# A change to a kernel

A Trainium2 kernel in Tile. Each change is traced through the code before it is run; then its result is given, and at the end why.

## The inputs

From the reference program:

~~~python
D_MODEL = 1024
BATCH = 1
SEQ = 1024
DEPTH = 2
DEC_BATCH = 8
DEC_SEQ = 16
PAST_LEN = 128
CHUNK = 64
N_LAYERS_A = DEPTH // 2
N_LAYERS_B = DEPTH - N_LAYERS_A
HEAD_DIM = 64
N_HEADS = D_MODEL // HEAD_DIM
N_KV_HEADS = 4
GROUP = N_HEADS // N_KV_HEADS
WINDOW_A = 128
LEFT_CHUNKS_A = WINDOW_A // CHUNK
LEFT_CHUNKS_B = 8
WINDOW_B = LEFT_CHUNKS_B * CHUNK
MAX_REL = 128
N_REL = 2 * MAX_REL + 1
D_FF = 4 * D_MODEL
EPS = 1e-6
NEG = -1e30
kernel_name = "yoco_chunk_stream_encoder_step"
_drawn_inputs = setup_inputs
def setup_inputs(seed: int = 0) -> dict:
    key = jax.random.key(seed)
    ks = jax.random.split(key, 24)
    nrm = lambda k, shape, scale: jax.random.normal(k, shape, jnp.float32) * scale
    len_a = min(WINDOW_A, PAST_LEN)
    len_b = min(WINDOW_B, PAST_LEN)
    qkv_w = (N_HEADS + 2 * N_KV_HEADS) * HEAD_DIM
    return {
        "x_prompt": nrm(ks[0], (BATCH, SEQ, D_MODEL), 1.0),
        "x_sample": nrm(ks[1], (DEC_BATCH, DEC_SEQ, D_MODEL), 1.0),
        "cache_k_a": nrm(ks[2], (N_LAYERS_A, DEC_BATCH, len_a, N_KV_HEADS, HEAD_DIM), 1.0),
        "cache_v_a": nrm(ks[3], (N_LAYERS_A, DEC_BATCH, len_a, N_KV_HEADS, HEAD_DIM), 1.0),
        "cache_k_b": nrm(ks[4], (DEC_BATCH, len_b, N_KV_HEADS, HEAD_DIM), 1.0),
        "cache_v_b": nrm(ks[5], (DEC_BATCH, len_b, N_KV_HEADS, HEAD_DIM), 1.0),
        "g_attn": 1.0 + nrm(ks[6], (DEPTH, D_MODEL), 0.05),
        "g_mlp": 1.0 + nrm(ks[7], (DEPTH, D_MODEL), 0.05),
        "w_qkv_a": nrm(ks[8], (N_LAYERS_A, D_MODEL, qkv_w), D_MODEL ** -0.5),
        "g_q_a": 1.0 + nrm(ks[9], (N_LAYERS_A, HEAD_DIM), 0.05),
        "g_k_a": 1.0 + nrm(ks[10], (N_LAYERS_A, HEAD_DIM), 0.05),
        "sink_a": nrm(ks[11], (N_LAYERS_A, N_HEADS), 0.5),
        "w_o_a": nrm(ks[12], (N_LAYERS_A, N_HEADS * HEAD_DIM, D_MODEL), (N_HEADS * HEAD_DIM) ** -0.5),
        "g_kv": 1.0 + nrm(ks[13], (D_MODEL,), 0.05),
        "w_kv": nrm(ks[14], (D_MODEL, 2 * N_KV_HEADS * HEAD_DIM), D_MODEL ** -0.5),
        "g_k_b": 1.0 + nrm(ks[15], (HEAD_DIM,), 0.05),
        "w_q_b": nrm(ks[16], (N_LAYERS_B, D_MODEL, N_HEADS * HEAD_DIM), D_MODEL ** -0.5),
        "g_q_b": 1.0 + nrm(ks[17], (N_LAYERS_B, HEAD_DIM), 0.05),
        "rel_bias_b": nrm(ks[18], (N_LAYERS_B, N_HEADS, N_REL), 0.5),
        "w_o_b": nrm(ks[19], (N_LAYERS_B, N_HEADS * HEAD_DIM, D_MODEL), (N_HEADS * HEAD_DIM) ** -0.5),
        "w_up": nrm(ks[20], (DEPTH, D_MODEL, D_FF), D_MODEL ** -0.5),
        "w_down": nrm(ks[21], (DEPTH, D_FF, D_MODEL), D_FF ** -0.5),
    }
def setup_inputs(seed=0):
    import zlib
    import numpy as np
    out = dict(_drawn_inputs(seed))
    spreads = {}
    factors = {'g_q_a': 4.268, 'g_q_b': 8.0, 'sink_a': 7.199}
    for name, (base, spread) in spreads.items():
        noise = np.random.default_rng([zlib.crc32(name.encode()), seed]).standard_normal(out[name].shape)
        drawn = base * np.exp(spread * noise) if base else spread * noise
        out[name] = __import__('jax').numpy.asarray(drawn.astype(out[name].dtype))
    for name, factor in factors.items():
        out[name] = (out[name] * factor).astype(out[name].dtype)
    return out
~~~

## The kernel

This version passes the check below. Parts that the changes do not touch are left out, as marked.

~~~python
from contextlib import ExitStack, nullcontext
import numpy as np
import concourse.bass as bass
import concourse.tile as tile
from concourse import mybir
F32 = mybir.dt.float32
F32R = mybir.dt.float32r
AF = mybir.ActivationFunctionType
ALU = mybir.AluOpType
AX = mybir.AxisListType
PE = mybir.EngineType.PE
P = 128
D = 1024
KC = D // P
NT = 8
# ... lines 16 to 22 left out
FB = 256
# ... lines 24 to 43 left out
)
NEG_H = ((4, 6), (6, 12, 1))
RAW_AT = ((7, 8, 9, 10, 0, 6, 4, 3), (3, 9, 5, 4, 8, 6, 10, 7))
EPS = 1e-6
BIG = 1e30
NREL = 257
SLOPES = [float(np.float32(2.0) ** np.float32(-8.0 * h / H)) for h in range(1, H + 1)]
C_BA = 0
C_SA = 256
C_SL = 544
C_SL2 = 560
C_ISL = 576
C_SLS = 592
C_W = 596
def shape_constants():
    c = np.zeros((P, C_W), np.float32)
    q = np.arange(P)[:, None]
    k = np.arange(2 * P)[None, :]
    ba = np.abs(q + P - k).astype(np.float32)
    ba[:64, 192:256] = BIG
    ba[64:, 0:64] = BIG
    c[:, C_BA : C_BA + 256] = ba
    sa = np.full((P, 288), BIG, np.float32)
    i = np.arange(16)
    for hh in range(4):
        for b in range(2):
            r = slice(hh * 32 + b * 16, hh * 32 + b * 16 + 16)
            sa[r, b * P : (b + 1) * P] = P + i[:, None] - np.arange(P)[None, :]
            sa[r, 256 + b * 16 : 256 + b * 16 + 16] = np.abs(i[:, None] - i[None, :])
    c[:, C_SA : C_SA + 288] = sa
    s = np.array(SLOPES, np.float32)
    c[:, C_SL : C_SL + H] = s
    c[:, C_SL2 : C_SL2 + H] = s * s / HD
    c[:, C_ISL : C_ISL + H] = 1.0 / s
    c[:, C_SLS : C_SLS + KV] = s.reshape(KV, G).T[np.arange(P) // 32]
    return c
def halves(t):
    return [t[:, 0:4], t[:, 4:8]]
class Build:
    def __init__(self, tc, ins, outs):
        self.tc = tc
        self.nc = tc.nc
        self.ins = ins
        self.outs = outs
# ... lines 88 to 93 stand in the diff
            pools[tag] = st.enter_context(
                self.tc.tile_pool(
                    name=f"ps_{name}_{tag}", bufs=bufs, space=bass.MemoryType.PSUM,
                    reuse_waits="tile",
                )
            )
        self.roles = {r: (pools[t], t) for r, t in roles.items()}
    def pool(self, st, name, bufs=1, side=None):
        return st.enter_context(
            self.tc.tile_pool(name=name, bufs=bufs, side=side, reuse_waits="tile")
        )
    def pad(self, st, name, n, side=None):
        self.pool(st, name, side=side).tile([P, n], F32, tag="pad", name="pad")
    def split(self, hi, lo, src, hi_eng="act", lo_eng="dve"):
        nc = self.nc
        if hi_eng == "act":
            a = nc.scalar.copy(hi, src)
        elif hi_eng == "pool":
            a = nc.gpsimd.tensor_copy(hi, src)
        else:
            a = nc.vector.tensor_copy(hi, src)
        e = nc.vector if lo_eng == "dve" else nc.gpsimd
        return a, e.tensor_tensor(lo, src, hi.bitcast(F32), ALU.subtract)
    def raw(self, shape):
        self.nraw += 1
        pool, tag = self.raws[self.nraw % len(self.raws)]
        return pool.tile(shape, F32, tag=tag, name=tag, bufs=2)
    def load_block(self, dst, w, n0, g, ks=range(0, KC, 2), act=False):
        nc = self.nc
        wr = w.rearrange("(k p) n -> p k n", p=P)
        for k0 in ks:
            raw = self.raw([P, 2, 512])
            nc.sync.dma_start(raw, wr[:, k0 : k0 + 2, n0 : n0 + 512])
            split = lambda k0=k0, raw=raw: self.split_g(
                dst[:, 0, k0 : k0 + 2, :], dst[:, 1, k0 : k0 + 2, :], raw, g, k0, act
            )
            if self.later is None:
                split()
            else:
                self.later.append(split)
    def load_wo(self, dst, w, half, ks):
        for k in ks:
            raw = self.raw([P, D])
            r0 = (half * 4 + k) * P
            self.nc.sync.dma_start(raw, w[r0 : r0 + P, :])
            def split(k=k, raw=raw, paced=self.later is not None):
                a, _ = self.split(dst[:, 0, k, :], dst[:, 1, k, :], raw)
# ... lines 141 to 154 left out
    def split_g(self, hi, lo, raw, g, k0, act):
        nc = self.nc
        for k in range(raw.shape[1]):
            s = self.gcol[:, g * KC + k0 + k : g * KC + k0 + k + 1]
            if "g" in self.engs and not act:
                nc.gpsimd.tensor_scalar(hi[:, k], raw[:, k], s, 1.0, ALU.mult, ALU.mult)
            else:
                z = nc.scalar.activation(hi[:, k], raw[:, k], AF.Copy, scale=s)
                if act:
                    self.behind(self.lp, z)
            nc.vector.scalar_tensor_tensor(
                lo[:, k], raw[:, k], s, hi[:, k].bitcast(F32), ALU.mult, ALU.subtract
            )
    def wslot(self, kc=KC, n=512):
        self.nw += 1
        return self.wa[(self.nw + 1) % 2].tile([P, 2, kc, n], F32R, tag="w", name="w")
    def stats(self, small, junk, x, t):
        nc = self.nc
        ssq = small.tile([P, 1], F32, tag="xssq", name="xssq")
        nc.scalar.activation(junk, x, AF.Square, accum_out=ssq)
        nc.vector.tensor_scalar(self.vx[:, t : t + 1], ssq, 1.0 / D, EPS, ALU.mult, ALU.add)
# ... lines 176 to 190 left out
    def q_stage1(self, work, small, ps, t, nb, fold):
# ... lines 192 to 194 left out
        qr = work.tile([P, 8, HD], F32, tag="qr", name="qr", bufs=self.qrb)
# ... lines 196 to 233 left out
    def kv_stage1(self, work, small, ps, t, gk, gq8, gkq8, vst, v8, kout, vout):
        nc = self.nc
        ps3 = ps[:, 0:256].rearrange("p (h d) -> p h d", d=HD)
        kw = work.tile([P, 2, KV, HD], F32, tag="kw", name="kw")
# ... lines 238 to 262 left out
        return self.k_stack(work, kn, gq8 if kout is not None else gkq8)
    def k_stack(self, work, kn, gq8):
        nc = self.nc
        ks = work.tile([P, KV, HD], F32, tag="ks", name="ks")
# ... lines 267 to 294 left out
    def load_halves(self, layer, half, t, a, b, e=None):
# ... lines 296 to 323 left out
    def score_a(self, apool, small, t, j, qT, probs):
        nc = self.nc
        t0 = max(0, t - 1)
        W = (t - t0 + 1) * P
# ... lines 328 to 332 left out
        for i2 in range(0, G, 2):
            s = self.psum("s", [P, 2, 256], "ps_s")
            for i in range(i2, i2 + 2):
                for v in range(2):
                    mv = self.KT[:, t0 : t + 1, j, v, :]
# ... lines 338 to 374 left out
    def score_b(self, apool, small, t, j, qT, probs):
        nc = self.nc
        t0 = max(0, t - 4)
        nk = t - t0 + 1
# ... lines 379 to 389 left out
        for i2 in range(0, G, 2):
# ... lines 391 to 396 left out
            for i in range(len(sf)):
                mm(sf[i], i2 + i, t0, nf)
            sn2 = self.psum("s", [P, 2, 256], "ps_sn")
            sn = [sn2[:, 0, 0:near], sn2[:, 1, 0:near]]
            for i in range(2):
                mm(sn[i], i2 + i, t0 + nf, nk - nf)
# ... lines 403 to 438 left out
    def score_w(self, apool, small, t, j, qT, probs):
        nc = self.nc
        t0 = max(0, t - 4)
        nk = t - t0 + 1
# ... lines 443 to 447 left out
        for i2 in range(0, G, 2):
            sl = [self.psum("s", [P, 512], "ps_s")[:, 0:W] for _ in range(2)]
            for i in range(2):
                for v in range(2):
                    nc.tensor.matmul(
                        sl[i], qT[:, i2 + i, :], self.KT[:, t0 : t0 + nk, j, v, :],
# ... lines 454 to 498 left out
        kb = up.tile([P, 288], F32R, tag="kb", name="kb")
# ... lines 500 to 544 left out
            )
            li = self.sink_norm(small, nm, self.ssink[:, j : j + 1], l, 1)
        else:
            nc.vector.tensor_tensor_reduce(s, s, bias, 1.0, BIG, ALU.add, ALU.min, mn)
            nc.scalar.activation(p, s, AF.Exp, bias=mn, scale=-1.0, accum_out=l)
            li = small.tile([P, 1], F32, tag="sli", name="sli")
            self.mark = nc.vector.reciprocal(li, l)
        nc.scalar.activation(p[:, 0:256], p[:, 0:256], AF.Copy, scale=li)
        nc.scalar.activation(pn[:, bp * 32 : bp * 32 + 32], p[:, 256:288], AF.Copy, scale=li)
        yield
        pt2 = self.psum("u", [P, 3, P], "ps_utp")
        nc.tensor.transpose(pt2[:, 0, :], p[:, 0:128], self.ident)
        nc.tensor.transpose(pt2[:, 1, :], p[:, 128:256], self.ident)
        nc.tensor.transpose(pt2[:, 2, :], pn, self.ident)
        pts = up.tile([P, 3, P], F32, tag="pts", name="pts")
        nc.scalar.copy(pts, pt2)
        yield
        po = self.psum("u", [64, 2, 2, 32], "ps_uo")
        pof = po.rearrange("p a b q -> p (a b q)")
        nc.tensor.matmul(pof, vc[:, 0, :], pts[:, 0, :], start=True, stop=False)
        nc.tensor.matmul(pof, vc[:, 1, :], pts[:, 1, :], start=False, stop=False)
        nc.tensor.matmul(pof, v8[:, j * HD : j * HD + HD], pts[:, 2, :], start=False, stop=True)
        so = up.tile([P, 2, 32], F32, tag="so", name="so")
        for par in range(2):
            nc.scalar.copy(so[par * 64 : par * 64 + 64], po[:, :, par, :])
        nc.sync.dma_start(
            self.oTd[layer][j // 2][ST][:, 0, 2 * (j % 2) : 2 * (j % 2) + 2, bp * 32 : bp * 32 + 32], so
        )
    def load_gvec(self, pool, g, tag, mul=None):
        t = pool.tile([P, HD], F32, tag=tag, name=tag)
        self.nc.sync.dma_start(t, g.partition_broadcast(P))
        if mul is not None:
            self.nc.vector.tensor_scalar(t, t, mul, None, ALU.mult)
        return t
    def x_in(self, t):
        return self.xp_in[t * P : (t + 1) * P, :] if t < NT else self.xs_in
    def norm(self, small, junk, x):
        nc = self.nc
        ssq = small.tile([P, 1], F32, tag="mssq", name="mssq")
        nc.scalar.activation(junk, x, AF.Square, accum_out=ssq)
        ms = small.tile([P, 1], F32, tag="mms", name="mms")
        nc.vector.tensor_scalar(ms, ssq, 1.0 / D, EPS, ALU.mult, ALU.add)
        rs = small.tile([P, 1], F32, tag="mrs", name="mrs")
        nc.gpsimd.tensor_tensor(rs, ms, self.mhalf[:, 0:1], ALU.pow)
        return nc.vector.scalar_tensor_tensor(x, x, rs, self.gb, ALU.mult, ALU.mult)
# ... lines 590 to 596 stand in the diff
            lo, hi = slice(0, 512), slice(512, 1024)
            def O(t, z):
                if t in self.kept:
                    xs[t] = self.kept[t]
                    return
                if len(xs) % 5 < 2:
                    xs[t] = self.rawp.tile([P, D], F32, tag="raw", name="x")
                else:
                    xs[t] = work.tile([P, D], F32, tag="x", name="x", bufs=3)
                nc.sync.dma_start(xs[t], self.xd[t])
                if t in self.wo_done:
                    return
                with self.tc.high_priority(WO_PRIO) if len(osp) < 2 else nullcontext():
                    load_o(t, z)
            def load_o(t, z):
                o = work.tile([P, 4, P], F32, tag=f"o{z}", name="o")
                oh = work.tile([P, 4, P], F32R, tag=f"oh{z}", name="oh")
                ol = work.tile([P, 4, P], F32R, tag=f"ol{z}", name="ol")
                self.last = oh.bitcast(F32)
                self.load_halves(layer, 1, t, o, lambda: self.last, nc.vector)
                self.split(oh, ol, o)
                osp[t] = oh, ol
            def M(t):
                x = xs[t]
                for n in range(2) if t not in self.wo_done else ():
                    nn = slice(n * 512, n * 512 + 512)
                    ps = self.psum("m", [P, 512], "ps_wo")
                    self.wo_proj(ps, *osp[t], wo, nn)
                    nc.vector.tensor_tensor(x[:, nn], ps, x[:, nn], ALU.add)
# ... lines 626 to 632 stand in the diff
                    nc.tensor.transpose(ps[:, k, :], src[:, k * P : (k + 1) * P], self.ident)
                self.split(dst[0][:, d, c], dst[1][:, d, c], ps)
            def S(i):
                x1, x2 = xs[i], xs[i + NT // 2]
                s = self.sums() if i else self.sums0
                tt = nc.gpsimd.tensor_tensor
                tt(s[0], x2[:, lo], x2[:, hi], ALU.add)
                tt(s[1], s[0], x1[:, lo], ALU.subtract)
                tt(s[2], x1[:, lo], x2[:, lo], ALU.subtract)
                tt(s[3], x1[:, hi], s[1], ALU.subtract)
                return [x1[:, lo], x1[:, hi], x2[:, hi], *s]
            def T(i, src):
                c = slice(i * P, i * P + P)
                for p in (0, 1, 2, 3, 4, 5, 6):
                    turn(src[p], sx[p], c, slice(0, 4))
# ... lines 648 to 659 stand in the diff
                for f in pend:
                    f()
                pend = []
                if t == ST:
                    def sample():
                        for h in range(2):
                            turn(xs[ST][:, h * 512 : h * 512 + 512], x8, slice(0, P), slice(4 * h, 4 * h + 4))
                    pend.append(sample)
                elif (t + 4) % NT in ready:
                    i = t % 4
                    T(i, S(i))
            for f in pend:
                f()
    def combos(self, a11, a12, a21, a22, s):
        tt = self.nc.vector.tensor_tensor
        tt(s[0], a21, a22, ALU.add)
        tt(s[1], s[0], a11, ALU.subtract)
        tt(s[3], a12, s[1], ALU.subtract)
        tt(s[2], a11, a21, ALU.subtract)
    def mm3(self, ps, ah, al, bh, bl, first, last):
        mm = self.nc.tensor.matmul
        a = mm(ps, ah, bh, start=first, stop=False, skip_group_check=True)
        mm(ps, ah, bl, start=False, stop=False, skip_group_check=True)
        return a, mm(ps, al, bh, start=False, stop=last, skip_group_check=True)
    def behind(self, a, b):
        self.tc.add_manual_dep(b.ins, a.ins.name, AFTER, reason="order")
    def follow(self, a, b):
        if self.pe is not None:
            self.behind(self.pe, a)
        self.pe = b
    def up_pools(self, st, layer):
        sx = [None] * 8
        for p in (6, 2, 3, 5, 7, 4, 1, 0):
            pool = self.pool(st, f"h{p}_{layer}", side="right")
            shape = [P, KC, P] if p == 7 else [P, 4, NT // 2 * P]
            sx[p] = [pool.tile(shape, F32R, tag=f"sx{v}", name="sx") for v in range(2)]
        qp = self.pool(st, f"uq{layer}", side="right")
        rp = self.pool(st, f"ur{layer}", side="right")
        return sx[:7], sx[7], (qp, rp)
    def up_raw(self, layer, pools, b):
        rp = pools[1]
        wu = self.ins["w_up"][layer].rearrange("(h k p) n -> h p k n", h=2, p=P)
        raw = []
        for h in range(2):
            r = rp.tile([P, 4, FB], F32, tag="r", name="ru", bufs=3)
            self.nc.sync.dma_start(r, wu[h, :, :, b * FB : (b + 1) * FB])
            raw.append(r)
        return raw
    def mlp_up(self, layer, sx, x8, rp, raw0):
        nc = self.nc
        tt = nc.vector.tensor_tensor
        with ExitStack() as st:
            self.psum_pools(
# ... lines 713 to 720 stand in the diff
            hp = self.pool(st, f"uh{layer}")
            def weights(b):
                raw = self.up_raw(layer, rp, b) if b else raw0
                quad = []
                for h in range(2):
                    q = [
                        take(f"q{b % 2}{v}") if h else rp[0].tile([P, 4, FB], F32R, tag=f"q{v}", name="wq")
                        for v in range(2)
                    ]
                    self.split(q[0], q[1], raw[h])
                    quad.append(q)
                b11, b12 = raw[0][:, :, 0:P], raw[0][:, :, P:FB]
                b21, b22 = raw[1][:, :, 0:P], raw[1][:, :, P:FB]
                t = b11, b22, b12, b21
                tt(t[0], b12, b11, ALU.subtract)
                tt(t[2], b22, b12, ALU.subtract)
                tt(t[1], b22, t[0], ALU.subtract)
                tt(t[3], b21, t[1], ALU.subtract)
                ts = [None] * 4
                for n in (1, 2, 0, 3):
                    w = take(f"t{b % 2}{n}")
                    self.split(w[:, 0], w[:, 1], t[n])
                    ts[n] = w[:, 0], w[:, 1]
                q = lambda h, n: [quad[h][v][:, :, n * P : n * P + P] for v in range(2)]
                return quad, [q(0, 0), q(1, 0), q(1, 1), ts[3], ts[0], ts[1], ts[2]]
            def act(t, src):
                a = nc.scalar.activation(t, src, AF.Relu)
                nc.scalar.activation(t, t, AF.Square)
                return a
            def sample(eh, quad):
                s8 = self.psum("s", [P, FB], "ps_s8")
                z = []
                for h in range(2):
                    for k in range(4):
                        kk = h * 4 + k
                        z.append(self.mm3(
                            s8, x8[0][:, kk], x8[1][:, kk], quad[h][0][:, k], quad[h][1][:, k],
                            kk == 0, kk == KC - 1,
                        ))
                self.follow(z[0][0], z[-1][1])
                self.marks = []
                for h in range(2):
                    self.marks.append(act(eh[h][:, 0:P], s8[:, h * P : h * P + P]))
            def turn(eh):
                t8 = self.psum("t", [P, 2, P], "ps_t8")
# ... lines 766 to 811 left out
            def wtile(tag):
                return home[tag].tile([P, 4, FB] if tag[0] == "q" else [P, 2, 4, P], F32R, tag=tag, name="w")
            new = {t: wtile(t) for tags in groups for t in tags}
# ... lines 815 to 883 left out
    def mlp_down(self, layer, out):
# ... lines 885 to 887 left out
        with ExitStack() as st:
            self.psum_pools(st, f"dn{layer}", dict(z=(2, 1), c=(6, 1)), dict(c="c"))
            kinds = dict(
                a=([P, 2, 4, 3 * P], F32R), w=([P, 2, 4, 512], F32R), r=([P, 4, 512], F32),
                s=([P, 4, 512], F32), x=([P, D], F32),
# ... lines 893 to 970 left out
            def split_w(n):
                if n < total:
                    w = ws[n] = take(f"w{n % 2}")
                    low[n].append(self.split(w[:, 0], w[:, 1], src.pop(n))[1])
            def split_h(n):
                if n < total:
                    a = aa[n]
                    low[n] = [self.split(a[:, 0], a[:, 1], a[:, 1].bitcast(F32))[1]]
            low, total_of = {}, {}
            banks = None
# ... lines 981 to 1017 left out
            self.behind(self.marks[-1], low[0][1])
            for z in (*low[0], total_of.get(1)):
# ... lines 1020 to 1022 left out
            for n, (s, p, g, first, final, reads, _) in enumerate(seq):
# ... lines 1024 to 1032 left out
                for z in low.get(n + 1, ()):
                    chain(z)
                if first:
                    banks = [self.psum("c", [P, 512], "ps_c") for _ in range(3)]
# ... lines 1037 to 1047 left out
                for i in range(3):
# ... lines 1049 to 1051 left out
                    z = [
                        self.mm3(
                            banks[i], a[:, 0, k, c], a[:, 1, k, c], w[:, 0, k], w[:, 1, k],
# ... lines 1055 to 1059 left out
                    for o, v in reads:
                        if o in adds:
                            nc.scalar.activation(adds[o][i], banks[i], AF.Copy, scale=float(v))
# ... lines 1063 to 1068 left out
                        if opened[o] is not None and o != HELD:
                            nc.scalar.activation(x, banks[i], AF.Copy, scale=float(v))
# ... lines 1071 to 1073 left out
                        chain(tt(x, x, banks[i], ALU.add if v > 0 else ALU.subtract))
# ... lines 1075 to 1127 left out
    def prep_gains(self):
        nc, I = self.nc, self.ins
        with ExitStack() as st:
            self.psum_pools(st, "pg", dict(m=(1, 1)), dict(m="m"))
# ... lines 1132 to 1149 left out
    def run(self):
# ... lines 1151 to 1157 left out
        self.order = list(range(NT)) + [ST]
        self.out_order = [0, 1, ST] + list(range(2, NT))
        with ExitStack() as top:
            cp = self.pool(top, "const")
            self.pad(top, "edge", 104, "right")
            dp = top.enter_context(tc.tile_pool(name="dram", bufs=1, space=bass.MemoryType.DRAM))
            self.dp = dp
            def const(shape, name):
                return cp.tile(shape, F32, tag=name, name=name)
            eye = cp.tile([P, P], F32, tag="eye", name="eye")
            nc.sync.dma_start(eye, I["eye"])
            self.identr = cp.tile([P, P], F32R, tag="identr", name="identr")
            nc.vector.tensor_copy(self.identr, eye)
            self.ident = self.identr.bitcast(F32)
            self.mhalf = const([P, 8], "mhalf")
            nc.vector.memset(self.mhalf, -0.5)
            self.gcol = const([P, 5 * KC], "gcol")
            self.vx = const([P, NTILE], "vx")
            self.ex = const([P, NTILE], "ex")
            self.rx = const([P, NTILE], "rx")
            self.ivx = const([P, NTILE], "ivx")
            def dram(shape, name):
                return dp.tile(shape, F32, tag=name, name=name)
            self.oTd = [
                [
                    [dram([P, 2 if t < NT and CFG[l]["o2"] else 1, 4, P], f"oTd{l}_{b}_{t}")
                     for t in range(NTILE)]
                    for b in range(2)
                ]
                for l in range(2)
            ]
            self.xp = [dram([3, P, D], f"xp{i}") for i in range(3)]
            self.xd = {t: self.xp[i][n] for i in range(3) for n, t in enumerate(PARTS[i])}
            self.hTd = [dram([P, 2, KC, P], f"hTd{t}") for t in range(NTILE)]
            self.hd = [dram([P, RANK, 4, 3 * P], f"hd{n}") for n in range(2)]
            self.qT8d = [[dram([P, 512], f"qT8d{l}_{j}") for j in range(KV)] for l in range(2)]
            self.o2 = [c["o2"] for c in CFG]
            self.kT8d = [dram([P, KV, P], f"kT8d{l}") for l in range(2)]
            self.prep_gains()
            flat = lambda a: a.rearrange("b s h d -> (b s) (h d)")
            self.kv_out = [
                {7: (flat(nka_p[0]), flat(nva_p[0])), ST: (flat(nka_s[0]), flat(nva_s[0]))},
                {t: tuple(flat(a)[(t - 4) * P : (t - 3) * P, :] for a in (nkb_p, nvb_p))
                 for t in range(4, NT)},
            ]
            self.kv_out[1][ST] = flat(nkb_s), flat(nvb_s)
            y = lambda t: y_pf[t * P : (t + 1) * P, :] if t < NT else y_sf
            for layer in range(2):
                with ExitStack() as st:
                    low = st.enter_context(ExitStack())
                    self.rawp = self.pool(low, f"raw{layer}", 2)
                    self.wa = [self.pool(low, f"wa{layer}")]
                    self.nw = 0
                    keep = self.pool(low, f"keep{layer}")
                    self.gb = keep.tile([P, D], F32, tag="gb", name="gb")
                    self.sums = lambda: [
                        keep.tile([P, 512], F32, tag=f"s{n}", name="s") for n in range(4)
                    ]
                    self.sums0 = self.sums()
                    self.kept = {}
                    with ExitStack() as more:
                        self.wa.append(self.pool(more, f"wb{layer}"))
                        wo = self.attention(layer)
                    sx, x8, rp = self.up_pools(st, layer)
                    raw0 = self.up_raw(layer, rp, 0)
                    self.wo_phase(layer, sx, x8, wo)
                    low.close()
                    self.mlp_up(layer, sx, x8, rp, raw0)
                self.mlp_down(layer, y if layer else lambda t: self.xd[t])
    def sinks(self, ring):
        nc, I = self.nc, self.ins
        self.cst = ring.tile([P, C_W], F32, tag="cst", name="cst")
        nc.sync.dma_start(self.cst, I["consts"])
        self.sink = ring.tile([P, H], F32, tag="sink", name="sink")
        nc.sync.dma_start(self.sink, I["sink_a"][0].partition_broadcast(P))
        self.usink = ring.tile([P, H], F32, tag="usink", name="usink")
        nc.vector.tensor_tensor(self.usink, self.sink, self.cst[:, C_ISL : C_ISL + H], ALU.mult)
        nc.vector.tensor_scalar(self.usink, self.usink, -1.0, None, ALU.mult)
        self.ssink = ring.tile([P, KV], F32, tag="ssink", name="ssink")
        sk = I["sink_a"][0]
        for i in range(G):
            nc.sync.dma_start(
                self.ssink[i * 32 : i * 32 + 32, :],
                sk[i : i + 13 : 4].partition_broadcast(32),
            )
        self.nslope = ring.tile([P, KV], F32, tag="nslope", name="nslope")
        nc.vector.tensor_scalar(self.nslope, self.cst[:, C_SLS : C_SLS + KV], -1.0, None, ALU.mult)
        self.susink = ring.tile([P, KV], F32, tag="susink", name="susink")
        rsl = ring.tile([P, KV], F32, tag="rsl", name="rsl")
        nc.vector.reciprocal(rsl, self.nslope)
        nc.vector.tensor_tensor(self.susink, self.ssink, rsl, ALU.mult)
    def attention(self, layer):
        nc, I = self.nc, self.ins
        A = layer == 0
        if A:
            wkv_src, kv0, gkv = I["w_qkv_a"][0], 1024, 0
            wq_src, gq = I["w_qkv_a"][0], 0
            wo_src = I["w_o_a"][0]
            g_k, g_q = I["g_k_a"][0], I["g_q_a"][0]
            ck, cv = I["cache_k_a"][0], I["cache_v_a"][0]
# ... lines 1258 to 1264 left out
        psp = () if A else cfg["psp"]
        self.engs = cfg["eng"]
        self.later = None
        with ExitStack() as st:
            roles = dict(s="s", m="m", n=cfg["n"], q=cfg["q"], t="g", v="g", u="g", x="s")
            roles = {r: tag if tag in cfg["banks"] else "g" for r, tag in roles.items()}
            self.psum_pools(st, f"at{layer}", cfg["banks"], roles)
            small = self.pool(st, f"sm{layer}", 4 if A else 3)
            self.pad(st, f"smpad{layer}", 32 if A else 256)
            hpool = self.pool(st, f"ht{layer}")
            work = self.pool(st, f"work{layer}")
            ring = self.pool(st, f"ring{layer}")
            self.pad(st, f"ringpad{layer}", 168 if A else 64)
# ... lines 1278 to 1280 left out
            self.scratch = lambda s, d, n: work.tile(s, d, tag="scr", name=n, bufs=2)
# ... lines 1282 to 1285 left out
            self.raws = [(self.rawp, "raw")]
# ... lines 1287 to 1292 left out
            second = cfg["second"]
            hts, qTs, qss, kss, probs, oTs, xr = {}, {}, {}, {}, {}, {}, {}
            x_src = self.x_in if A else lambda t: self.xd[t]
            def X(t):
                if A:
                    xr[t] = work.tile([P, D], F32, tag="x", name="x", bufs=2)
# ... lines 1299 to 1302 left out
                else:
                    xr[t] = self.rawp.tile([P, D], F32, tag="raw", name="x")
                nc.sync.dma_start(xr[t], x_src(t))
            def N(t, at="h"):
# ... lines 1307 to 1311 left out
                elif at == "p" and A:
# ... lines 1313 to 1323 left out
                self.stats(small, self.scratch([P, D], mybir.dt.bfloat16, "junk"), x, t)
                self.token_scales(t, True)
                hts[t] = hh, hl
                if at == "h" and t and not (t == NT - 1 == second[0]):
# ... lines 1328 to 1333 left out
            def R(t):
                if t == NT - 1 == second[0]:
                    return
                if A and t == ST:
                    hh = work.tile([P, 2, 4, P], F32R, tag="x", name="hh", bufs=2)
                    hl = work.tile([P, 2, 4, P], F32R, tag="x", name="hl", bufs=2)
# ... lines 1340 to 1355 left out
            def K1(t, role="m"):
                def done(ps):
                    ko, vo = self.kv_out[layer].get(t, (None, None))
                    vst, v = (self.VS[:, t], None) if t < NT else (None, v8)
                    kss[t] = self.kv_stage1(work, small, ps, t, gk, gq8, gkq8, vst, v, ko, vo)
                return chunks(t, lambda: wkv, done, role)
            def K2(t):
                if t < NT:
                    self.k_transpose(kss.pop(t), [self.KT[:, t, :, v] for v in range(2)])
                else:
                    kt8 = self.rawp.tile([P, KV, P], F32R, tag="raw", name="kt8")
                    self.k_transpose(kss.pop(t), [kt8])
                    nc.sync.dma_start(self.kT8d[layer], kt8.bitcast(F32))
            def Q1(t, nb, role="m"):
                def done(ps):
                    qss[t] = self.q_stage1(work, small, ps, t, nb, A)
# ... lines 1372 to 1378 left out
            def kts(g):
                t, j = groups[g]
                t0 = max(0, t - (1 if A else 4))
                p = probs.pop((t, j))
                if A:
# ... lines 1384 to 1386 left out
                n = t - t0 + 1
                return [(get(kt), self.VS[:, t0 + kt, j, :], kt == 0, kt == n - 1) for kt in range(n)]
            def S():
                for g, (t, j) in enumerate(groups):
                    if not A and g in (15, 16):
                        bias_b(g - 13)
                    f = self.score_a if A else self.score_b
                    if not A and self.sb and t in (2, 3):
# ... lines 1395 to 1398 left out
            def O(g, pv):
                t, j = groups[g]
                if self.o2[layer]:
                    self.pv_store(apool, pv, self.oTd[layer][j // 2][t], j)
                    return
                if j % 2 == 0:
                    oTs[t] = work.tile([P, 4, P], F32, tag="oT", name="oT")
                self.pv_out(apool, pv, oTs[t], j)
                if j % 2 == 1:
                    nc.sync.dma_start(self.oTd[layer][j // 2][t][:, 0], oTs[t])
            def V(g, fills=()):
# ... lines 1410 to 1434 left out
                O(g, pv)
# ... lines 1436 to 1441 left out
            def WO(t, half):
# ... lines 1443 to 1445 left out
                if kind == 0:
                    oh = work.tile([P, 4, P], F32R, tag="ks", name="oh")
                    ol = work.tile([P, 4, P], F32R, tag="kw", name="ol")
                elif kind == 1:
                    oh = work.tile([P, 4, P], F32R, tag="qr", name="oh", bufs=self.qrb)
                    ol = work.tile([P, 4, P], F32R, tag="qr", name="ol", bufs=self.qrb)
# ... lines 1452 to 1454 left out
                self.split(oh, ol, o, "pool" if "O" in self.engs else "act", "pool" if "o" in self.engs else "dve")
                home = cfg["xt"].get(("AB"[half], t))
                if home == "x":
                    xt = work.tile([P, D], F32, tag="x", name="xo", bufs=2)
                elif home in ("hh", "hl"):
                    xt = hpool.tile([P, D], F32, tag=home, name="xo")
                else:
                    xt = self.rawp.tile([P, D], F32, tag="raw", name="xo")
                if home == "keep":
# ... lines 1464 to 1466 left out
                def chunk(i):
# ... lines 1468 to 1472 left out
                    self.wo_proj(ps, oh, ol, wo[half], nn, [k])
# ... lines 1474 to 1486 left out
            groups = [(t, j) for b in range(2) for t in (second if b else range(NT)) for j in (2 * b, 2 * b + 1)]
            wq = {}
            wkv = self.wslot()
            if A:
# ... lines 1491 to 1520 left out
            if A:
# ... lines 1522 to 1535 left out
            if A:
# ... lines 1537 to 1570 left out
            order = st.enter_context(ExitStack())
            if cfg["order"]:
                order.enter_context(self.tc.manual_schedule(engines=cfg["order"]))
# ... lines 1574 to 1576 left out
            def prefetch(g):
                for c, t in plan.get(g, ()):
                    if c in "AB":
                        pre[c, t] = WO(t, "AB".index(c))
            def work_of(g):
                f = []
                for c, t in plan.get(g, ()):
# ... lines 1584 to 1587 left out
            plan = cfg["plan"]
            wo = [None, None]
# ... lines 1590 to 1598 left out
            def load(n, i):
                if n == 0:
                    if i == 0:
                        wq[1] = self.wslot()
                    if 2 not in psp:
                        self.load_block(wq[1], wq_src, 512, gq, [2 * i], A)
                    else:
                        self.load_split(wq[1], 2, [2 * i, 2 * i + 1])
                else:
                    if i == 0:
                        wo[n - 1] = self.wslot(4, 1024)
                    if n + 2 not in psp:
                        self.load_wo(wo[n - 1], wo_src, n - 1, [i])
                    else:
                        self.load_split(wo[n - 1], n + 2, [i])
            def settle(f):
                late, self.later = self.later, [] if A else None
                for i, z in enumerate(late or ()):
                    f.insert(len(f) * i // len(late) + i, z)
            if A:
                self.later = []
            for s in range(2 * NT):
# ... lines 1621 to 1642 left out
                elif s == 6:
                    R(second[1] if A else ST)
                elif n < 2 * NT:
                    R(second[n - NT])
# ... lines 1647 to 1650 left out
                if q < 2 * NT:
                    f.insert(cfg["q2"], lambda: Q2(second[q - NT] if q >= NT else q, q // NT))
                f.insert(d, step(u))
                settle(f)
                prefetch(2 * s + 2)
                V(2 * s + 1, f)
                if s == 4 and A:
                    R(ST)
                if s == 6 and not A:
                    R(second[1])
                loads(2 * s + 1)
                u_prev = u
            self.later = None
            run(work_of(32))
            self.wo_done = {t for g in plan for c, t in plan[g] if c == "B"}
            for _ in u_prev:
                pass
            for xt in self.kept.values():
                n = self.norm(small, self.scratch([P, D], mybir.dt.bfloat16, "junk"), xt)
                self.behind(self.mark, n)
            order.close()
        return wo[1]
def make_plan(tail, second):
    plan = {}
    for s in range(2 * NT):
        if s + 2 < NT:
            plan[2 * s] = [("Q", s + 2)]
        elif s + 2 < 2 * NT:
            plan[2 * s] = [("R", second[s + 2 - NT])]
        if s + 3 < NT:
            plan[2 * s + 1] = [("K", s + 3)]
    plan[13] = [("R", ST)]
    plan.update(tail)
    return plan
SECOND = [[7, 0, 4, 1, 5, 2, 6, 3], list(range(NT))]
WO_PRIO = 600
AFTER = mybir.DependencyInfo(mybir.DependencyClass.NoSync, mybir.DependencyReason.DATA)
EARLY = (300, 150, 110, 90)
DOWN_HOME = (
    "s1", "r0", "o0", "+512", "s0", "o1", "+512", "r3", "x5", "x6", "x7", "bias", "r4", "r5", "+384", "x8", "x0", "x2", "+640",
    "a0", "x1", "x3", "x4", "r6", "a1", "a2", "w0", "w1", "r7", "r8", "r9", "r10",
)
TAIL = 6
LATER = 3
AHEAD = 3
X_AT = ({1: (4, 5), 12: (2, 3)}, {1: (4, 5), 12: (2, 3), 33: (1,)})
HELD = 1
WO_ORDER = [[0, 4, 1, 5, 2, 6, 7, 3, ST], [0, 4, 1, 5, 6, 2, 7, 3, ST]]
# ... lines 1699 to 1705 stand in the diff
_INS = [
    "x_prompt", "x_sample", "cache_k_a", "cache_v_a", "cache_k_b", "cache_v_b",
    "g_attn", "g_mlp", "w_qkv_a", "g_q_a", "g_k_a", "sink_a", "w_o_a",
    "g_kv", "w_kv", "g_k_b", "w_q_b", "g_q_b", "rel_bias_b", "w_o_b", "w_up", "w_down",
]
_OUTS = [
    ((1, 1024, 1024), "float32"),
    ((8, 16, 1024), "float32"),
    ((1, 1, 128, 4, 64), "float32"),
    ((1, 1, 128, 4, 64), "float32"),
    ((1, 512, 4, 64), "float32"),
    ((1, 512, 4, 64), "float32"),
    ((1, 8, 16, 4, 64), "float32"),
    ((1, 8, 16, 4, 64), "float32"),
    ((8, 16, 4, 64), "float32"),
    ((8, 16, 4, 64), "float32"),
]
def kernel(**inputs):
    import concourse.bacc as bacc
    from concourse.bass_utils import run_bass_kernel_spmd
    nc = bacc.Bacc("TRN2", target_bir_lowering=False, num_devices=1, dynamic_dma_scratch_size=2048)
    arrays, ins = {}, {}
    given = {n: np.ascontiguousarray(inputs[n]) for n in _INS}
    given["consts"] = shape_constants()
    given["eye"] = np.eye(P, dtype=np.float32)
    for name, a in given.items():
        arrays[f"in_{name}"] = a
        ins[name] = nc.dram_tensor(
            f"in_{name}", a.shape, mybir.dt.from_np(a.dtype), kind="ExternalInput"
        ).ap()
    outs = []
    for i, (shape, dtype) in enumerate(_OUTS):
        dt = mybir.dt.from_np(np.dtype(dtype))
        outs.append(nc.dram_tensor(f"out_{i}", shape, dt, kind="ExternalOutput").ap())
    with tile.TileContext(nc, **TC_KW) as tc:
        Build(tc, ins, outs).run()
    r = run_bass_kernel_spmd(nc, [arrays], core_ids=[0])
    return tuple(r.results[0][f"out_{i}"] for i in range(len(_OUTS)))
~~~

## The check

Each version is built for the chip and then run in the instruction-level simulator with its race detector on. The run must end, and the outputs must be finite and agree with the reference within bounds. A version can fail by a data race, a semaphore race, a deadlock, NaN or inf, wrong values, a read of memory that it has not written, or a refusal by the build. The simulator fills memory that was never written with NaN and refuses most reads of bytes that still belong to an earlier tile. Tile gives a tile its slot at its first write; tiles of one tag take their slots in the order in which the code first writes them, while other ready work may be reordered; a deadlock over slots is found when the kernel is built.

## Change 1, to the kernel above

~~~diff
--- before.py
+++ after.py
@@ -88,6 +88,9 @@
     def psum(self, role, shape, name):
         pool, tag = self.roles[role]
         return pool.tile(shape, F32, tag=tag, name=name)
+    def psum_junk(self):
+        pool, tag = self.roles["j"]
+        return pool.tile([P, D], mybir.dt.bfloat16, tag=tag, name="junk")
     def psum_pools(self, st, name, banks, roles):
         pools = {}
         for tag, (bufs, _) in banks.items():
@@ -590,7 +593,7 @@
     def wo_phase(self, layer, sx, x8, wo):
         nc = self.nc
         with ExitStack() as st:
-            self.psum_pools(st, f"wo{layer}", dict(m=(4, 1), g=(3, 1)), dict(m="m", n="g"))
+            self.psum_pools(st, f"wo{layer}", dict(m=(4, 1), g=(3, 1), j=(1, 1)), dict(m="m", n="g", j="j"))
             work = self.pool(st, f"wow{layer}")
             small = self.pool(st, f"wosm{layer}", 2)
             osp, xs = {}, {}
@@ -626,7 +629,7 @@
                 if t not in self.wo_done:
                     nc.scalar.dma_start(self.xd[t], x)
                 if t not in self.kept:
-                    self.norm(small, work.tile([P, D], mybir.dt.bfloat16, tag="junk", name="junk"), x)
+                    self.norm(small, self.psum_junk(), x)
             def turn(src, dst, c, d):
                 ps = self.psum("n", [P, 4, P], "ps_n")
                 for k in range(4):
@@ -648,12 +651,13 @@
             order = WO_ORDER[layer]
             ready, pend = set(), []
             z = 0
+            zs = 1 if layer else 2
             for t in order[:2]:
-                O(t, z % 2)
+                O(t, z % zs)
                 z += t not in self.wo_done
             for n, t in enumerate(order):
                 if n + 2 < NTILE:
-                    O(order[n + 2], z % 2)
+                    O(order[n + 2], z % zs)
                     z += order[n + 2] not in self.wo_done
                 M(t)
                 ready.add(t)
@@ -713,8 +717,8 @@
                 st, f"up{layer}", dict(x=(2, 1), z=(2, 1), y=(2, 1), s=(1, 1), t=(1, 1)),
                 dict(x="x", y="y", z="z", s="s", t="t"),
             )
-            groups = [[f"t0{n}" for n in (1, 2, 0, 3)] + ["q00", "q01"], ["t11", "t12"], ["t10", "t13"], ["q10", "q11"]]
-            home = {}
+            groups = [[f"t0{n}" for n in (1, 2, 0, 3)], ["t11", "t12"], ["t10", "t13"], ["q10", "q11"]]
+            home = dict(q00=rp[0], q01=rp[0])
             for n, tags in enumerate(groups):
                 wp = self.pool(st, f"uw{n}_{layer}")
                 home.update((t, wp) for t in tags)
@@ -1699,7 +1703,7 @@
 CFG = [
     dict(banks=dict(g=(5, 1), s=(2, 1), m=(1, 1)), q_bufs=4, order={}, second=SECOND[0], plan=make_plan({15: [('A', 0)], 17: [('A', 1)], 19: [('A', 2)], 21: [('A', 3)], 23: [('A', 4)], 25: [('A', 5)], 30: [('A', 7)], 31: [('A', 6)], 32: [('A', 8), ('B', 0), ('B', 4), ('B', 7)]}, SECOND[0]),
         la=3, prio=0, xt={('A', 8): 'x', ('B', 7): 'x', ('B', 0): 'keep', ('B', 4): 'keep'}, late=0, eng='cgu', k2=3, q2=9, lead=3, sf=0, up=(99, 2, 0, 3), ld=((9, 9, 10, 10), (11, 11, 12, 13), (26, 27, 28, 29)), n='g', q='g', qrb=1, np=3, bias_bufs=3, p_bufs=3, psp=(), wr='mmmm', wt=(0, 0, 2, 0, 2, 2, 0, 0, 2), rx=1, kd=1, o2=0, sb=0),
-    dict(banks=dict(g=(4, 1), s=(3, 1), m=(1, 1)), q_bufs=4, order={}, second=SECOND[1], plan=make_plan({15: [('A', 0)], 17: [('A', 1)], 19: [('A', 2)], 21: [('A', 3)], 23: [('A', 4)], 25: [('A', 5)], 27: [('A', 8)], 28: [('A', 7)], 29: [('A', 6)], 31: [('B', 0), ('B', 4), ('B', 1)], 32: [('B', 5)]}, SECOND[1]),
+    dict(banks=dict(g=(4, 1), s=(3, 1), m=(1, 1)), q_bufs=4, order={}, second=SECOND[1], plan=make_plan({15: [('A', 0)], 17: [('A', 1)], 19: [('A', 2)], 21: [('A', 3)], 23: [('A', 4)], 25: [('A', 5)], 27: [('A', 8)], 28: [('A', 7)], 29: [('A', 6)], 31: [('B', 0), ('B', 4), ('B', 1)], 32: [('B', 5), ('B', 2), ('B', 3)]}, SECOND[1]),
         la=2, prio=1000, xt={('B', 0): 'keep', ('B', 4): 'keep', ('B', 1): 'hh', ('B', 5): 'hl', ('B', 2): 'hh', ('B', 3): 'hl'}, late=0, eng='Ogu', k2=3, q2=6, lead=9, sf=0, up=(4, 2, 0, 99), ld=((11, 11, 11, 11), (11, 11, 11, 11), (26, 27, 28, 29)), n='g', q='g', qrb=2, np=2, bias_bufs=2, p_bufs=10, psp=(), wr='mmmm', wt=(0, 0, 0, 1, 1, 1, 1, 1, 2), rx=0, kd=1, o2=1, sb=3),
 ]
 TC_KW = dict(schedule_with_timeline_sim=True)
~~~

### Trace

1. The hunks in order.
   - `psum_junk` is new: a `[P, D]` bf16 tile from the pool and tag of role `"j"`.
   - `wo_phase` pools: PSUM gains tag `j` with one buffer, beside `m` (4) and `g` (3).
   - `M(t)`: the junk operand of `self.norm` moves from the SBUF pool `work` to PSUM.
   - `zs = 1 if layer else 2`: the tags `o{z}`, `oh{z}`, `ol{z}` use one set in layer 1 and two sets in layer 0.
   - `mlp_up`: `q00` and `q01` leave the first `uw` pool, and `home` maps them to `rp[0]`.
   - `CFG[1]`: plan slot 32 gains `('B', 2)` and `('B', 3)`.

2. PSUM space in `wo_phase`. The banks are 4 + 3 + 1 = 8, and a partition has 8 banks of 2 KiB. The junk tile has 1024 columns of 2 bytes, which is 2048 bytes, exactly one bank. Each `m` tile `[P, 512]` F32 and each `g` tile `[P, 4, P]` F32 is also one bank. The sum fits exactly. Whether the pools before and after overlap is governed by the ExitStack: the attention pools close before `wo_phase` opens, and the `wo` pools close before `mlp_up`.

3. Legality of the junk write. The line in `norm` is `nc.scalar.activation(junk, x, AF.Square, accum_out=ssq)`. Here `junk` is bf16 in PSUM, with x in SBUF and ssq in SBUF. The Trainium skill's PSUM page states that a ScalarE or VectorE write whose start address is in PSUM must have a 4-byte dtype. The ISA headers assert it, and the back end's BIR verifier checks it ("all PSUM writer dtypes should be 4-byte aligned"). The page adds that the back end applies the rule at a static address, and a narrow write at a register-held offset reaches the chip.

4. Is this address static? The tile comes from `pool.tile([P, D], mybir.dt.bfloat16, ...)` in a fully unrolled Python loop, `for n, t in enumerate(order)`. No register offset appears, so Tile assigns a constant address. The operand is therefore a narrow ScalarE write to PSUM at a static address, which is exactly the refused form. A possible counter: the verifier's quoted message speaks of "4-byte aligned", and the tile starts at a bank boundary. The page's wording of the rule is about dtype, and bf16 is 2 bytes.

5. Is the write reached? `M` calls `norm` when `t not in self.kept`. The order of layer 0 is `[0, 4, 1, 5, 2, 6, 7, 3, ST]`, and `kept` holds at most those with home `keep`, (B,0) and (B,4). So tiles 1, 5, 2, 6, 7, 3 and ST reach it: seven narrow writes in layer 0. The call cannot be skipped.

6. Had the write been accepted, would its content matter? No line reads `junk`; only `ssq` is used, through `accum_out`. The lost half-words on the chip would be harmless. Order between successive junk writes rests on one engine and one slot, with Tile releasing it. The bank is held by `j` alone, so no TensorE write meets it. This leaves refusal as the only concern about the bank.

7. The `zs` change. In layer 1, z % 1 is 0, so every `O` takes `o0`, `oh0`, `ol0` with one buffer. `wo_done` for layer 1 becomes {0, 4, 1, 5, 2, 3}. The order is `[0, 4, 1, 5, 6, 2, 7, 3, ST]`; tiles not done are 6, 7 and ST. `O(6)` is called at n = 2, `O(7)` at n = 4, before `M(6)` in that same turn, and `O(ST)` at n = 6 before `M(7)`.

8. Does this order deadlock? At n = 4 the code emits `O(7)`, whose `load_o` first writes `o0`, `oh0`, `ol0`, and then emits `M(6)`, which reads the old `oh0`/`ol0`. The new tile waits for the release of the old one, and the release depends on readers traced later in the program: the matmuls of `M(6)`. On SP, the load for `O(7)` waits only on `o0`'s split, already emitted. The split into `oh0` sits in ACT's and DVE's order, behind whose wait `M(6)` must run on PE, then DVE's add. If ACT and DVE are kept in program order, the DVE low split waits on PE, and PE's matmuls need only `osp[6]`, `wo` and a free `m` bank. The four `m` banks have no earlier user in this phase, since tiles 0, 4, 1 and 5 are in `wo_done`. `M(6)`'s two banks are free, so PE proceeds.

9. One point in that step needs the closure rule: `self.last = oh.bitcast(F32)` is passed into `load_halves` as a lambda result, and its body is left out. It probably writes the second O half into the `oh` slot. On SP this would hold later loads until `M(6)`'s matmuls, which need no later SP load: `xs[6]` was requested at `O(6)`. So the wait ends. The scheduler also allocates at first write among ready work. No cycle is printed.

10. The plan additions. `xt` already names `('B', 2): 'hh'` and `('B', 3): 'hl'`, so `WO(2, 1)` takes `hpool` tag `hh`, whose earlier user is `('B', 1)`. At slot 32, `work_of(32)` runs (B,5), (B,2), (B,3), each emitted in the plan's order, with prefetch of all three issued earlier through `prefetch(2 * s + 2)`. (B,1) stands in slot 31, so its tile in `hh` has its readers traced with slot 31's work. `prefetch(32)` is called before `V(31, f)` at s = 15, so (B,2)'s `xt` could be allocated before (B,1)'s chunks are emitted; whether `WO` writes it then lies in left-out lines. The `oh`/`ol` kinds come from `wt`, also partly left out. This hazard stays open.

11. `home = dict(q00=rp[0], q01=rp[0])`. `rp` is the pair `(qp, rp)` from `up_pools`, so `rp[0]` is `qp`. In `weights`, the half h = 0 uses `rp[0].tile(..., tag=f"q{v}")`, tags `q0` and `q1`; the new tags are `q00`, `q01`, distinct, of shape `[P, 4, FB]` through `wtile`. That costs 2 × 4 × 256 × 4 = 8192 bytes more on the right side, taken from the left `uw0`. During `wo_phase` the right pool coexists with `work`, which lost 2 KiB of junk, and in layer 1 one set of o tiles, 6 KiB. In layer 0 the saving printed is only 2 KiB against 8 KiB; the total cannot be formed from the printed lines, but allocation of pools in the builder may refuse. This is a second road to the same letter.

12. Weighing. Met first is the build: seven bf16 ScalarE writes into PSUM at static addresses in layer 0 alone, which the Trainium skill says the verifier refuses, and a possible shortage of space in layer 0. Against it stands the chance that the check's build does not run that verifier or treats only alignment, whereupon the junk is unread and the version could pass, with the `hh` reuse at slot 32 as the remaining risk of a deadlock. The forecast is a refusal of the build, with moderate certainty.

Verdict before the run: the build refuses it (chance of passing: 36 in 100).

### Result

The version was refused by the build.

~~~text
ValueError: Not enough space for pool "wow0" with 24 kb per partition, max_allocated=0 in MemoryType.SB. There was 20 kb per partition left
  Pool allocated at kernel.py:105
  line 1745, in kernel: Build(tc, ins, outs).run()
  line 1164, in run: with ExitStack() as top:
~~~

## Trying a fix

The message says that `wow0` asks for 24 KB per partition and 20 KB are left. In `wo_phase(0)` the pool `work` holds three `x` tiles of 4 KB and the six tiles `o0`, `o1`, `oh0`, `oh1`, `ol0`, `ol1` of 2 KB: 24 KB without junk. The right pool `qp` is open at that time. The line `home = dict(q00=rp[0], q01=rp[0])` adds two `[P, 4, FB]` tiles of 4 KB to it, so 28 KB became 20 KB, while junk gave back only 2 KB. Layer 1 needs 18 KB, because `zs` is 1 there. A repair has to supply 4 KB in layer 0. Returning `q00` and `q01` to the first `uw` pool for layer 0 alone gives 8 KB, restores that layer's working `mlp_up` layout, and keeps its two sets of `o` tiles.

~~~diff
--- before.py
+++ after.py
@@ -720,4 +720,6 @@
             groups = [[f"t0{n}" for n in (1, 2, 0, 3)], ["t11", "t12"], ["t10", "t13"], ["q10", "q11"]]
             home = dict(q00=rp[0], q01=rp[0])
+            if not layer:
+                groups[0] += ["q00", "q01"]
             for n, tags in enumerate(groups):
                 wp = self.pool(st, f"uw{n}_{layer}")
~~~

In layer 0 `home.update` maps both tags to the first `uw` pool again, so `wow0` finds 28 KB for 24 KB. Layer 1 keeps the move and should find 20 KB for 18 KB. The patch adds no tile. Behind the space fault may stand the narrow bf16 write to PSUM of trace step 3 or the `hh` reuse of step 10; neither has been reached so far, and they carry most of the remaining risk. Chance of passing: 66 in 100.

The patched version was refused by the build.

~~~text
DOES NOT COMPILE: (Activation: I-5372)Source Kernel "kernel:"File "kernel.py",line 587 [INTERNAL_ERROR] [NCC_IBIR311] Only Matmult and Memset instructions can write BF16 outputs to PSUM
[cut]
~~~

### A second try, on top of the first

The space fault is gone, and another fault that it hid now shows. The message is NCC_IBIR311 on an Activation at line 587: only Matmult and Memset may write BF16 to PSUM. Counting back from `def wo_phase`, line 587 is the `Square` activation in `norm`. The change set this off with the bf16 tile in `psum_junk`, as trace steps 3 to 5 found. A repair that keeps the junk tile in PSUM has to supply a 4-byte output. A `[P, D]` F32 tile would take two banks where 4 + 3 + 1 already fill all 8, so the tile becomes `[P, 512]` F32. `norm` then squares two halves into separate columns of `ssq` and adds them. This keeps junk in PSUM and all bank counts. No other printed activation writes bf16 to PSUM.

~~~diff
--- before.py
+++ after.py
@@ -91,5 +91,5 @@
     def psum_junk(self):
         pool, tag = self.roles["j"]
-        return pool.tile([P, D], mybir.dt.bfloat16, tag=tag, name="junk")
+        return pool.tile([P, 512], F32, tag=tag, name="junk")
     def psum_pools(self, st, name, banks, roles):
         pools = {}
@@ -584,8 +584,13 @@
     def norm(self, small, junk, x):
         nc = self.nc
-        ssq = small.tile([P, 1], F32, tag="mssq", name="mssq")
-        nc.scalar.activation(junk, x, AF.Square, accum_out=ssq)
+        w = junk.shape[1]
+        n = D // w
+        ssq = small.tile([P, n], F32, tag="mssq", name="mssq")
+        for i in range(n):
+            nc.scalar.activation(junk, x[:, i * w : (i + 1) * w], AF.Square, accum_out=ssq[:, i : i + 1])
+        if n == 2:
+            nc.vector.tensor_tensor(ssq[:, 0:1], ssq[:, 0:1], ssq[:, 1:2], ALU.add)
         ms = small.tile([P, 1], F32, tag="mms", name="mms")
-        nc.vector.tensor_scalar(ms, ssq, 1.0 / D, EPS, ALU.mult, ALU.add)
+        nc.vector.tensor_scalar(ms, ssq[:, 0:1], 1.0 / D, EPS, ALU.mult, ALU.add)
         rs = small.tile([P, 1], F32, tag="mrs", name="mrs")
         nc.gpsimd.tensor_tensor(rs, ms, self.mhalf[:, 0:1], ALU.pow)
~~~

The activation output is now F32 and fills exactly one bank, 512 columns of 4 bytes, so NCC_IBIR311 no longer applies. The kept tiles in attention pass a `[P, D]` junk tile, so they run one chunk as before. `ssq` grows by 4 bytes within its padded slot. Slot scheduling was already completed before the back end spoke, which makes a deadlock unlikely, though the added instructions alter the order slightly. A race or wrong value behind the build remains the open risk. Chance of passing: 82 in 100.

The patched version passed the check.

The run confirms that both layers fit, that the back end accepts F32 junk, and that the deadlock and race checks pass; the patched version was not run on a chip. The patch cures both faults. It gives up layer 0's move of `q00` and `q01` and the single full-width `Square`, which becomes two activations and an add. An SBUF junk tile in `work` was another place, had `q00` and `q01` gone back to the first `uw` pool in layer 1 too. No run tested the `zs` hunk alone.

## Why change 1 failed

The deciding rule comes from the first message: a pool must fit in what the pools open beside it leave. Before the change, `q00` and `q01` sat in `uw0`, which opens in `mlp_up` after `wo_phase` and `low.close()`.

The second rule comes from the back end and agrees with the Trainium skill's PSUM page: a ScalarE write to PSUM at a static address needs a 4-byte dtype. The SBUF junk tile was outside that rule.

On a chip. The build refuses this version, so no program exists and nothing reaches a chip.

The trace in hindsight. The predicted refusal came, but first for another cause than the one ranked first. Step 11 held that cause and called it "a second road". Step 11 is false in "the total cannot be formed from the printed lines": the printed tiles beside `wow0` (`sx` 120, `qp` 16, `rp` 12, raw 8, `wa0` 32, `keep0` 12) make 200 KiB, and constants and the `edge` pad about 1.7. Of 224 KiB, under 22.3 remain, already less than the 24 needed.

Steps 3 to 5 named a real second fault: with the space mended, the back end refused the bf16 write. The patched version keeps layer 1's single `o` set and the `hh` reuse of step 10, and it passed, so neither was a deadlock or a race there. Steps 9 and 10 rested on left-out lines.

To carry over. When a tile moves to a pool opened earlier, add its bytes in every phase that pool now spans, layer by layer, and set them against savings that one layer may not get. A refusal can hide another: check the operand's dtype as well as its space when a tile moves to PSUM.
